# A change to a kernel

A Trainium2 kernel in Tile for eight cores. Each change is traced through the code before it is run; then its result is given, and at the end why.

## The inputs

From the reference program:

~~~python
D_MODEL = 1024
BATCH = 1
SEQ = 512
DEPTH = 1
N_META = 16
CHUNK = 128
PAD = CHUNK - N_META
RET_HEADS = 4
RET_DK = D_MODEL // RET_HEADS
RET_DV = 2 * RET_DK
SB_HEADS = D_MODEL // 64
SB_DH = 64
D_FF = -(-8 * D_MODEL // (3 * 256)) * 256
ROPE_BASE = 10000.0
NORM_EPS = 1e-6
GN_EPS = 1e-5
PROJ_SPLIT = (
    RET_HEADS * RET_DK,
    RET_HEADS * RET_DK,
    RET_HEADS * RET_DV,
    RET_HEADS * RET_DV,
    SB_HEADS * SB_DH,
    SB_HEADS * SB_DH,
    SB_HEADS * SB_DH,
    D_MODEL,
    D_MODEL,
)
PROJ_WIDTH = sum(PROJ_SPLIT)
kernel_name = "hybrid_retention_stickbreaking_block"
_drawn_inputs = setup_float32
def setup_float32(seed: int = 0) -> dict:
    key = jax.random.key(0)
    ks = jax.random.split(key, 12)
    f32 = jnp.float32
    nrm = lambda k, shape, fan: jax.random.normal(k, shape, f32) * (fan ** -0.5)
    gain = lambda k: 1.0 + 0.02 * jax.random.normal(k, (DEPTH, D_MODEL), f32)
    return {
        "x": jax.random.normal(ks[0], (BATCH, SEQ, D_MODEL), f32),
        "meta_tokens": jax.random.normal(ks[1], (N_META, D_MODEL), f32),
        "w_in": nrm(ks[2], (DEPTH, D_MODEL, PROJ_WIDTH), D_MODEL),
        "w_ret_out": nrm(ks[3], (DEPTH, RET_HEADS * RET_DV, D_MODEL), RET_HEADS * RET_DV),
        "w_sb_out": nrm(ks[4], (DEPTH, SB_HEADS * SB_DH, D_MODEL), SB_HEADS * SB_DH),
        "w_out": nrm(ks[5], (DEPTH, D_MODEL, D_MODEL), D_MODEL),
        "w_ffn_in": nrm(ks[6], (DEPTH, D_MODEL, 2 * D_FF), D_MODEL),
        "w_ffn_out": nrm(ks[7], (DEPTH, D_FF, D_MODEL), D_FF),
        "norm_mix_pre": gain(ks[8]),
        "norm_mix_post": gain(ks[9]),
        "norm_ffn_pre": gain(ks[10]),
        "norm_ffn_post": gain(ks[11]),
    }
def setup_float32(seed=0):
    import zlib
    import numpy as np
    out = dict(_drawn_inputs(seed))
    spreads = {}
    factors = {'norm_mix_post': 3.466, 'norm_ffn_pre': 3.518, 'norm_ffn_post': 4.904}
    for name, (base, spread) in spreads.items():
        noise = np.random.default_rng([zlib.crc32(name.encode()), seed]).standard_normal(out[name].shape)
        drawn = base * np.exp(spread * noise) if base else spread * noise
        out[name] = __import__('jax').numpy.asarray(drawn.astype(out[name].dtype))
    for name, factor in factors.items():
        out[name] = (out[name] * factor).astype(out[name].dtype)
    return out
def setup_inputs():
    return {k: jnp.asarray(v).astype(jnp.bfloat16) for k, v in setup_float32(0).items()}
~~~

## The kernel

This version passes the check below. Parts that the changes do not touch are left out, as marked.

~~~python
import numpy as np
import ml_dtypes
from concourse import mybir, bass
AF = mybir.ActivationFunctionType
ALU = mybir.AluOpType
BF = mybir.dt.bfloat16
F32 = mybir.dt.float32
ALL = [list(range(8))]
NEG = -1.0e30
def input_shard_spec():
    return {}
def _tables():
    bf = ml_dtypes.bfloat16
    half = 128
    inv = 10000.0 ** (-np.arange(half, dtype=np.float64) / half)
    pos = np.concatenate([np.arange(512) + 16, np.arange(16)]).astype(np.float64)
    ang = inv[:, None] * pos[None, :]
    rot = np.concatenate([np.cos(ang), np.sin(ang)], axis=1)
    decay = np.zeros((4, 128, 1024))
    s = np.arange(128)[:, None].astype(np.float64)
    t = np.arange(512)[None, :].astype(np.float64)
    for h in range(4):
# ... lines 23 to 35 left out
    mats = np.concatenate([ident, tri, ones, mask, trim, -1.0 * (seg(128) == 1), -1.0 * (seg(128) == 2), np.zeros((128, 64)), pair, quad], axis=1)
    return rot.astype(bf), decay.astype(bf), mats.astype(bf)
def kernel(tc, ins, outs):
# ... lines 39 to 42 left out
    mats_d = nc.inline_tensor(mats_np, name="mats_tab")
    pid = nc.sync.partition_id()
    head = pid // 2
    x, meta = ins["x"], ins["meta_tokens"]
    w_in = ins["w_in"]
    import contextlib
    with contextlib.ExitStack() as es:
        es.enter_context(tc.manual_schedule(engines={mybir.EngineType.PE, mybir.EngineType.Activation, mybir.EngineType.DVE, mybir.EngineType.Pool, mybir.EngineType.SP}))
        pool = es.enter_context(tc.sbuf_pool(name="sb", bufs=1))
        ps = es.enter_context(tc.psum_pool(name="ps", bufs=8))
        tags = {"th": "w_sq", "u": "w_sk", "sgx": "w_sk", "sgo": "w_sv", "yc": "w_sq", "kraw": "td", "uT": "graw", "sbr": "ysT",
                "xs": "t0", "h2allA": "t0", "h2allB": "t4", "w_rk": "t4", "w_rq": "t5", "aallA": "w_rv", "aallB": "w_rg", "w_fo1": "w_ro", "w_fo2": "w_so", "scr2": "hnT", "scr": "t5", "w_f": "spaT", "rallA": "t6", "rallB": "t7",
                "r1": "t6", "r2": "t7", "actA": "r3", "krc": "tb", "qrc": "tb", "krs": "tc", "qrs": "tc", "ysnd": "rot",
                "gt": "td", "msT": "sqT"}
        def T(shape, dt, name):
            return pool.tile(shape, dt, name=name, tag=tags.get(name, name))
        def P(shape=(128, 512), dt=F32):
            return ps.tile(list(shape), dt, name="bank", tag="bank")
        load = nc.sync.dma_start
        def after(ld, other):
            tc.add_manual_dep(ld.ins, other.ins.name, mybir.DependencyInfo(mybir.DependencyClass.Sync, mybir.DependencyReason.DATA), reason="load after exchange")
        mats = T([128, 8, 128], BF, "mats")
        xs = T([128, 4, 1024], BF, "xs")
        load(out=xs[:, 0, :], in_=x[0, 0:128, :])
        nc.scalar.dma_start(out=mats[:], in_=mats_d[:, :].rearrange("p (a b) -> p a b", a=8))
        for c in range(1, 4):
            load(out=xs[:, c, :], in_=x[0, 128 * c:128 * (c + 1), :])
        xm = T([48, 1024], BF, "xm")
        nc.gpsimd.memset(xm[:], 0.0)
        nc.scalar.dma_start(out=xm[0:16, :], in_=meta[:, :])
        nc.scalar.dma_start(out=xm[32:48, :], in_=meta[:, :])
        ident, tri, nones, mask = (mats[:, i, :] for i in range(4))
        trim = mats[:64, 4, 0:64]
        nonem = (mats[:, 4, 64:128], mats[:, 5, 0:64])
        gpre = T([128, 8], BF, "gpre")
        nc.scalar.dma_start(out=gpre[:], in_=ins["norm_mix_pre"][0, :].rearrange("(k p) -> p k", p=128))
        def wload(name, col0, n, mult):
            t = T([128, 8, n], BF, name)
            load(out=t[:], in_=w_in[0, :, bass.ds(mult * n + col0, n)].rearrange("(k p) c -> p k c", p=128))
            return t
        w_sq = wload("w_sq", 6144, 128, pid)
        w_sk = wload("w_sk", 7168, 128, pid)
        w_sv = wload("w_sv", 8192, 128, pid)
        w_rk = wload("w_rk", 1024, 256, head)
        w_rq = wload("w_rq", 0, 256, head)
        rot = T([128, 2, 528], BF, "rot")
        load(out=rot[:], in_=rot_d[:, :].rearrange("p (a t) -> p a t", a=2))
        w_rv = wload("w_rv", 2048, 256, pid)
        dec = T([128, 2, 512], BF, "dec")
        load(out=dec[:], in_=decay_d[bass.ds(head, 1), :, :].rearrange("o p (a t) -> p (o a) t", a=2))
        w_rg = wload("w_rg", 4096, 256, pid)
        w_ga = wload("w_ga", 9216, 128, pid)
        w_gb = wload("w_gb", 10240, 128, pid)
        xp = T([128, 512], BF, "xp")
        for h in range(2):
            load(out=xp[64 * h:64 * h + 64, :], in_=x[0, bass.ds(pid * 64, 64), 512 * h:512 * h + 512])
        xo = T([128, 2, 256], BF, "xo")
        gmp = T([128, 256], BF, "gmp")
        gfp = T([128, 256], BF, "gfp")
        for q in range(4):
            load(out=xo[32 * q:32 * q + 32, :, :], in_=x[0, bass.ds(pid * 64, 64), 256 * q:256 * q + 256].rearrange("(a t) c -> t a c", a=2))
            load(out=gmp[32 * q:32 * q + 32, :], in_=ins["norm_mix_post"][0:1, 256 * q:256 * q + 256].to_broadcast([32, 256]))
            load(out=gfp[32 * q:32 * q + 32, :], in_=ins["norm_ffn_post"][0:1, 256 * q:256 * q + 256].to_broadcast([32, 256]))
        gffn = T([128, 8], BF, "gffn")
        load(out=gffn[:], in_=ins["norm_ffn_pre"][0, :].rearrange("(k p) -> p k", p=128))
        w_so = T([128, 8, 1024], BF, "w_so")
        load(out=w_so[:], in_=ins["w_sb_out"][0].rearrange("(k p) c -> p k c", p=128))
        w_ro = T([128, 16, 1024], BF, "w_ro")
        load(out=w_ro[:, 0:8, :], in_=ins["w_ret_out"][0, 0:1024, :].rearrange("(k p) c -> p k c", p=128))
        w_o = T([128, 8, 1024], BF, "w_o")
        load(out=w_o[:], in_=ins["w_out"][0, :, :].rearrange("(k p) c -> p k c", p=128))
        wz = T([128, 512], BF, "wz")
        nc.vector.memset(wz[:], 0.0)
        def warm(n):
            b = P()
            for i in range(n):
                nc.tensor.matmul(b[:], lhsT=wz[:, 0:128], rhs=wz[:], start=i == 0, stop=i == n - 1)
        warm(8)
        nhalf = T([128, 8], F32, "nhalf")
        nc.gpsimd.memset(nhalf[:], -0.5)
        hnT = T([128, 8, 560], BF, "hnT")
        junk = T([128, 1024], BF, "junk")
        junk2 = T([128, 1024], BF, "junk2")
# ... lines 126 to 136 left out
        def square(eng, src, p, c):
            if eng == "a":
                nc.scalar.activation(junk[:p], src, AF.Square, accum_out=ssq[:p, c:c + 1])
            else:
                nc.vector.scalar_tensor_tensor(junk2[:p], src, 1.0, src, op0=ALU.mult, op1=ALU.mult, accum_out=ssq[:p, c:c + 1])
# ... lines 142 to 162 left out
        rs5 = T([128, 5], F32, "rs5")
        rsq = T([128, 5], F32, "rsq")
        nc.vector.tensor_scalar(ms5[:], ssq[:], 1.0 / 1024, 1e-6, op0=ALU.mult, op1=ALU.add)
        nc.gpsimd.tensor_tensor(rs5[:], ms5[:], nhalf[:, 0:5], op=ALU.pow)
        def projT(w, lo, with_meta=False):
            b = P()
            for k in range(8):
                nc.tensor.matmul(b[:], lhsT=w[:, k, lo:lo + 128], rhs=hnT[:, k, 0:512], start=k == 0, stop=k == 7)
            m = None
            if with_meta:
                m = P((128, 16))
                for k in range(8):
                    nc.tensor.matmul(m[:], lhsT=w[:, k, lo:lo + 128], rhs=hnT[:, k, 512:528], start=k == 0, stop=k == 7)
            return b, m
        def vproj(w, n, mm):
            per = 512 // n
            out = []
            for g in range(4 // per):
                b = P((128, per, n))
                for i in range(per):
                    c = g * per + i
                    for k in range(8):
                        nc.tensor.matmul(b[:, i, :], lhsT=hnT[:, k, 128 * c:128 * c + 128], rhs=w[:, k, :], start=k == 0, stop=k == 7)
                out.append(b)
            m = P((mm, n))
            for k in range(8):
                nc.tensor.matmul(m[:], lhsT=hnT[:, k, 512:512 + mm], rhs=w[:, k, :], start=k == 0, stop=k == 7)
            return out, m
        def pairproj(wa, wb):
            out = []
            for g in range(2):
                b = P((128, 4, 128))
                for i in range(4):
                    t0 = 64 * (4 * g + i)
                    for k in range(8):
                        for a, w in ((0, wa), (1, wb)):
                            nc.tensor.matmul(b[64 * a:64 * a + 64, i, :], lhsT=hnT[:, k, t0:t0 + 64], rhs=w(k), start=k == 0, stop=k == 7)
                out.append(b)
            return out
        def exchange(cc, n, dst, src, **pattern):
            i = cc.remote_dma_broadcast_einops(dst, src, remote_sem=cc.sems[n], **pattern)
            cc.wait_inc(cc.sems[n], i, acquire=[dst])
            return cc.last_trigger
        A2A = dict(rearrange="R p S f -> S p R f")
        ysall = T([128, 8, 64], BF, "ysall")
        gall = T([128, 8, 128], BF, "gall")
        yall = T([128, 8, 66], F32, "yall")
        tall = T([128, 8, 2, 64], BF, "tall")
        cm1 = tc.collective(replica_groups=ALL, shared_outs=[ysall[:], gall[:], yall[:], tall[:].rearrange("p r g f -> p r (g f)")], sems=4)
        cc1 = cm1.__enter__()
        bq, _ = projT(w_sq, 0)
        rsb = T([128, 512], F32, "rsb")
        br = P()
        bk, m = projT(w_sk, 0, True)
        for c in range(4):
            nc.tensor.matmul(br[:, 128 * c:128 * c + 128], lhsT=rs5[:, c:c + 1].to_broadcast([128, 128]), rhs=identf[:], start=True, stop=True)
        brm = P((128, 16))
        nc.tensor.matmul(brm[:], lhsT=rs5[:16, 4:5].to_broadcast([16, 128]), rhs=identf[:16, :16], start=True, stop=True)
        nc.scalar.activation(rsb[:], br[:], AF.Copy)
        rsbm = T([128, 16], F32, "rsbm")
        nc.scalar.activation(rsbm[:], brm[:], AF.Copy)
        nc.vector.tensor_tensor(rsq[:], rs5[:], rs5[:], op=ALU.mult)
        sqT = T([128, 512], BF, "sqT")
        nc.vector.scalar_tensor_tensor(sqT[:], bq[:], 0.125, rsb[:], op0=ALU.mult, op1=ALU.mult)
        skT = T([128, 512], BF, "skT")
        nc.vector.tensor_tensor(skT[:], bk[:], rsb[:], op=ALU.mult)
        skm = T([128, 64], BF, "skm")
        nc.gpsimd.memset(skm[:], 0.0)
        for h in range(2):
            nc.vector.tensor_tensor(skm[64 * h:64 * h + 64, 32 * h:32 * h + 16], m[64 * h:64 * h + 64, :], rsbm[64 * h:64 * h + 64, :], op=ALU.mult)
        sv = T([128, 5, 128], BF, "sv")
        nc.gpsimd.memset(sv[:, 0, :], 0.0)
        (bv,), m = vproj(w_sv, 128, 48)
        for c in range(4):
            nc.vector.tensor_scalar(sv[:, 1 + c, :], bv[:, c, :], rs5[:, c:c + 1], None, op0=ALU.mult)
        for h in range(2):
            nc.vector.tensor_scalar(sv[32 * h:32 * h + 16, 0, 64 * h:64 * h + 64], m[32 * h:32 * h + 16, 64 * h:64 * h + 64], rs5[32 * h:32 * h + 16, 4:5], None, op0=ALU.mult)
        def q0(j):
            return max(j - 1, 0) * 128
        def nrow(j):
            return 16 if j == 0 else 128
        banks = [[(0, 1, 0)], [(1, 1, 0)], [(0, 2, 0), (0, 4, 384)], [(1, 2, 0), (1, 4, 384)], [(0, 3, 0)], [(1, 3, 0)]]
        where = {(h, j): (i, lo) for i, bk in enumerate(banks) for h, j, lo in bk}
        wide = [512, 512, 512, 512, 256, 256]
        spaT = T([128, 14, 512], BF, "spaT")
        sp, aT = spaT[:, 0:7, :], spaT[:, 7:14, :]
        def view(t, h, j, lo, hi):
            i, c = where[h, j]
            return t[:, i, c + lo - q0(j):c + hi - q0(j)]
        def zmm(group, tiles, final):
            todo = [(t, e) for t, i in zip(tiles, group) for e in banks[i]]
            todo.sort(key=lambda te: te[1][2])
            for t, (h, j, lo) in todo:
                n = 512 - q0(j)
                k0 = 128 * (j - 1)
                nc.tensor.matmul(t[:, lo:lo + n], lhsT=skT[64 * h:64 * h + 64, k0:k0 + 128], rhs=sqT[64 * h:64 * h + 64, q0(j):512], start=lo == 0, stop=False)
            for t, (h, j, lo) in todo:
                nc.tensor.matmul(t[:, lo:lo + 128], lhsT=ident, rhs=mask, start=False, stop=final and (lo > 0 or j != 2))
        def soft(group):
            tiles = [P() for _ in group]
            zmm(group, tiles, True)
            for t, i in zip(tiles, group):
                nc.scalar.activation(sp[:, i, 0:wide[i]], t[:, 0:wide[i]], AF.Softplus)
        def zmeta(stop):
            t = P()
            nc.tensor.matmul(t[:64, :], lhsT=skm[:], rhs=sqT[:], start=True, stop=stop)
            return t
# ... lines 270 to 282 left out
        def attn(group):
            tiles = [P() for _ in group]
            zmm(group, tiles, False)
            for t, i in zip(tiles, group):
                for h, j, lo in banks[i]:
                    n = 512 - q0(j)
                    nc.tensor.matmul(t[:, lo:lo + n], lhsT=tri, rhs=sp[:, i, lo:lo + n], start=False, stop=j == 4)
                    if j < 4:
                        src, t0 = {1: (r2, 128), 2: (r3, 256), 3: (None, 384)}[j]
                        rhs = view(sp, h, 4, 384, 512) if src is None else src[:, h, t0:512]
                        nc.tensor.matmul(t[:, lo + t0 - q0(j):lo + n], lhsT=nones, rhs=rhs, start=False, stop=j != 2)
                nc.scalar.activation(aT[:, i, 0:wide[i]], t[:, 0:wide[i]], AF.Exp)
        def attn_meta():
            t = zmeta(False)
            nc.tensor.matmul(t[:64, :], lhsT=trim, rhs=sp[:64, 6, :], start=False, stop=False)
            for h in range(2):
                nc.tensor.matmul(t[:64, :], lhsT=nonem[h], rhs=r1[:, h, :], start=False, stop=h == 1)
            nc.scalar.activation(aT[:64, 6, :], t[:64, :], AF.Exp)
        kraw = T([128, 2, 528], BF, "kraw")
        qraw = T([128, 2, 512], BF, "qraw")
        def rkp(i):
            b, m = projT(w_rk, 128 * i, True)
            nc.scalar.activation(kraw[:, i, 0:512], b[:], AF.Copy)
            nc.vector.tensor_copy(kraw[:, i, 512:528], m[:])
        def rqp(i):
            b, _ = projT(w_rq, 128 * i)
            nc.scalar.activation(qraw[:, i, :], b[:], AF.Copy)
        def rotate(raw, n, name):
            tcos = T([128, 2, n], BF, name + "c")
            tsin = T([128, 2, n], BF, name + "s")
            o = T([128, 2, 640 if n > 512 else n], BF, name)
            if n > 512:
                nc.gpsimd.memset(o[:, :, 528:640], 0.0)
            nc.vector.tensor_tensor(tcos[:], raw[:], rot[:, 0:1, 0:n].to_broadcast([128, 2, n]), op=ALU.mult)
            nc.vector.tensor_tensor(tsin[:], raw[:], rot[:, 1:2, 0:n].to_broadcast([128, 2, n]), op=ALU.mult)
            nc.vector.tensor_tensor(o[:, 0, 0:n], tcos[:, 0, :], tsin[:, 1, :], op=ALU.subtract)
            nc.vector.tensor_tensor(o[:, 1, 0:n], tcos[:, 1, :], tsin[:, 0, :], op=ALU.add)
            return o
        sso, mso, rso, r2o, rho, c4o = (T([128, 1], F32, n) for n in ("sso", "mso", "rso", "r2o", "rho", "c4o"))
        sq2 = T([128, 2], F32, "sq2")
        csum = T([128, 2], F32, "csum")
        nc.vector.scalar_tensor_tensor(junk2[:, 0:512], xp[:], 1.0, xp[:], op0=ALU.mult, op1=ALU.mult, accum_out=sso[:])
        for a in range(2):
            nc.vector.scalar_tensor_tensor(junk2[:, 0:256], xo[:, a, :], 1.0, xo[:, a, :], op0=ALU.mult, op1=ALU.mult, accum_out=sq2[:, a:a + 1])
        def own_norm():
            bo = P((128, 4))
            nc.tensor.matmul(bo[:, 0:1], lhsT=pairm[:], rhs=sso[:], start=True, stop=True)
            nc.tensor.matmul(bo[:, 2:4], lhsT=quadm[:], rhs=sq2[:], start=True, stop=True)
            nc.vector.tensor_scalar(mso[:], bo[:, 0:1], 1.0 / 1024, 1e-6, op0=ALU.mult, op1=ALU.add)
            nc.vector.tensor_scalar(csum[:], bo[:, 2:4], 1024e-6, None, op0=ALU.add)
            nc.gpsimd.tensor_tensor(rso[:], mso[:], nhalf[:, 0:1], op=ALU.pow)
            nc.vector.tensor_tensor(r2o[:], rso[:], rso[:], op=ALU.mult)
            nc.vector.tensor_scalar(rho[:], rso[:], 0.5, None, op0=ALU.mult)
            nc.vector.tensor_scalar(c4o[:], r2o[:], 4.0, None, op0=ALU.mult)
        rkp(0)
        rkp(1)
        kr = rotate(kraw, 528, "kr")
        attn((0, 1, 2, 3))
        rqp(0)
        attn((4, 5))
        attn_meta()
        own_norm()
        rqp(1)
        qr = rotate(qraw, 512, "qr")
        rv = T([128, 5, 256], BF, "rv")
        bvs, m = vproj(w_rv, 256, 16)
        for g in range(2):
            nc.vector.tensor_copy(rv[:, 1 + 2 * g:3 + 2 * g, :], bvs[g][:])
        nc.gpsimd.memset(rv[:, 0, :], 0.0)
        nc.vector.tensor_copy(rv[:16, 0, :], m[:])
        yb = P()
        nc.tensor.matmul(yb[:], lhsT=sv[:64, 0, :], rhs=aT[:64, 6, :], start=True, stop=False)
        for j in (1, 2, 3, 4):
            for h in range(2):
                nc.tensor.matmul(yb[64 * h:64 * h + 64, q0(j):512], lhsT=sv[:, j, 64 * h:64 * h + 64],
                                 rhs=view(aT, h, j, q0(j), 512), start=False, stop=j == 4)
        ysT = T([128, 512], BF, "ysT")
        nc.vector.tensor_copy(ysT[:], yb[:])
        exchange(cc1, 0, ysall[:], ysT[:].rearrange("p (s f) -> p s f", s=8), **A2A)
        graw = T([128, 8, 128], BF, "graw")
        for g, b in enumerate(pairproj(lambda k: w_rg[:, k, 0:128], lambda k: w_rg[:, k, 128:256])):
            nc.scalar.activation(graw[:, 4 * g:4 * g + 4, :], b[:], AF.Copy)
        g_sent = exchange(cc1, 1, gall[:], graw[:], **A2A)
        after(load(out=w_ro[:, 8:16, :], in_=ins["w_ret_out"][0, 1024:2048, :].rearrange("(k p) c -> p k c", p=128)), g_sent)
        slot = {0: (0, 0), 1: (1, 0), 2: (2, 0), 4: (2, 384), 3: (3, 0)}
        sc = T([128, 4, 512], BF, "sc")
        for bk in range(4):
            bank = P()
            for j in (jj for jj in (0, 1, 2, 4, 3) if slot[jj][0] == bk):
                lo, n = slot[j][1], 512 - q0(j)
                k0 = 512 if j == 0 else 128 * (j - 1)
                for i in range(2):
                    nc.tensor.matmul(bank[:, lo:lo + n], lhsT=kr[:, i, k0:k0 + 128], rhs=qr[:, i, q0(j):512], start=i == 0, stop=i == 1)
            for j in (jj for jj in (0, 1, 2, 4, 3) if slot[jj][0] == bk):
                lo, n = slot[j][1], 512 - q0(j)
                d = dec[:, 1, :] if j == 0 else dec[:, 0, 0:n]
                nc.vector.scalar_tensor_tensor(sc[:, bk, lo:lo + n], bank[:, lo:lo + n], rsq[:, (j + 4) % 5:(j + 4) % 5 + 1], d, op0=ALU.mult, op1=ALU.mult)
        ysnd = T([128, 8, 66], F32, "ysnd")
        ysv = ysnd[:].rearrange("p s f -> p (s f)").bitcast(BF).rearrange("p (s f) -> p s f", s=8)
        for g in range(4):
            bank = P((128, 2, 128))
            for ii in range(2):
                b8 = 2 * g + ii
                last = b8 // 2 + 1
                for j in range(last + 1):
                    lo = slot[j][1] + 64 * b8 - q0(j)
                    for e in range(2):
                        nc.tensor.matmul(bank[64 * e:64 * e + 64, ii, :], lhsT=sc[:, slot[j][0], lo:lo + 64], rhs=rv[:, j, 128 * e:128 * e + 128], start=j == 0, stop=j == last)
            for ii in range(2):
                b8 = 2 * g + ii
                st = ysnd[:, b8, 64:66]
                nc.vector.tensor_scalar(ysv[:, b8, 0:128], bank[:, ii, :], 1.0, 0.0, op0=ALU.mult, op1=ALU.add, accum_out=st[:, 0:1])
                nc.scalar.activation(junk[:, 0:128], bank[:, ii, :], AF.Square, accum_out=st[:, 1:2])
        yav = yall[:].rearrange("p s f -> p (s f)").bitcast(BF).rearrange("p (s f) -> p s f", s=8)
        y_sent = exchange(cc1, 2, yall[:], ysnd[:], **A2A)
        w_f = T([128, 2, 8, 352], BF, "w_f")
        w_fa, w_fb = w_f[:, 0], w_f[:, 1]
        after(load(out=w_fa, in_=ins["w_ffn_in"][0, :, bass.ds(pid * 352, 352)].rearrange("(k p) c -> p k c", p=128)), y_sent)
        after(load(out=w_fb, in_=ins["w_ffn_in"][0, :, bass.ds(pid * 352 + 2816, 352)].rearrange("(k p) c -> p k c", p=128)), y_sent)
        w_fo = []
        wf = ins["w_ffn_out"][0].rearrange("(r q) c -> q r c", q=352)
        th = T([128, 8, 128], BF, "th")
        sgx = T([128, 8, 128], BF, "sgx")
        sgo = T([128, 8, 128], BF, "sgo")
        nc.scalar.activation(th[:], gall[:], AF.Tanh, scale=rho[:, 0:1])
        nc.vector.tensor_scalar(sgx[:], gall[:], r2o[:, 0:1], None, op0=ALU.mult)
        nc.vector.scalar_tensor_tensor(sgo[:], th[:], 1.0, sgx[:], op0=ALU.add, op1=ALU.mult)
        traw = T([128, 8, 2, 64], BF, "traw")
        gt = T([128, 512], F32, "gt")
        bg, _ = projT(w_ga, 0)
        nc.vector.tensor_tensor(gt[:], bg[:], rsb[:], op=ALU.mult)
        nc.scalar.activation(traw[:, :, 0, :], gt[:].rearrange("p (s f) -> p s f", s=8), AF.Tanh, scale=0.5)
        bgb, _ = projT(w_gb, 0)
        bst = P((128, 4, 2))
        stv = yall[:, :, 64:66].rearrange("p (h q) f -> p q h f", q=2)
        for q in range(2):
            nc.tensor.matmul(bst[:], lhsT=pairm[:], rhs=stv[:, q], start=q == 0, stop=q == 1)
        mv = T([128, 4, 2], F32, "mv")
        m2 = T([128, 4], F32, "m2")
# ... lines 422 to 425 left out
        u = T([128, 8, 128], BF, "u")
        nc.vector.tensor_scalar(mv[:], bst[:], 1.0 / 512, None, op0=ALU.mult)
        nc.vector.scalar_tensor_tensor(m2[:], mv[:, :, 0], c4o[:, 0:1], mv[:, :, 0], op0=ALU.mult, op1=ALU.mult)
        nc.vector.scalar_tensor_tensor(var[:], mv[:, :, 1], c4o[:, 0:1], m2[:], op0=ALU.mult, op1=ALU.subtract)
        nc.vector.tensor_scalar(v4[:], var[:], 0.0, 4e-5, op0=ALU.max, op1=ALU.add)
        nc.gpsimd.tensor_tensor(rs4[:], v4[:], nhalf[:, 0:4], op=ALU.pow)
# ... lines 432 to 444 left out
        h2all, aall, rall = [], [], []
# ... lines 446 to 450 left out
        cc2 = cm2.__enter__()
        w_fo.append(T([128, 8, 1024], BF, "w_fo0"))
        after(load(out=w_fo[0][:], in_=wf[0:128]), t_sent)
        pt = P((128, 8, 128), BF)
        uT = T([128, 8, 128], BF, "uT")
        for r in range(8):
            nc.tensor.transpose(pt[:, r, :], u[:, r, :], ident)
        nc.vector.tensor_copy(uT[:, 0:4, :], pt[:, 0:4, :])
        nc.scalar.activation(uT[:, 4:8, :], pt[:, 4:8, :], AF.Copy)
        sbr = T([128, 512], BF, "sbr")
        nc.scalar.activation(sbr[:], bs[:], AF.Copy)
        pts_ = P((128, 4, 128), BF)
        msT = T([128, 8, 64], BF, "msT")
        for j in range(4):
            nc.tensor.transpose(pts_[:, j, :], sbr[:, 128 * j:128 * j + 128], ident)
        for h in range(2):
            nc.vector.scalar_tensor_tensor(msT[:, 4 * h:4 * h + 4, :], tall[:, 4 * h:4 * h + 4, 1, :], 1.0, pts_[:, :, 64 * h:64 * h + 64], op0=ALU.add, op1=ALU.mult)
        scr = T([128, 8, 256], BF, "scr")
        scr2 = T([128, 16, 256], BF, "scr2")
        def ro_part(b, a, ks):
            for k in ks:
                for q in range(4):
                    nc.tensor.matmul(b[32 * q:32 * q + 32, :], lhsT=uT[:, k // 2, 64 * (k % 2) + 32 * a:64 * (k % 2) + 32 * a + 32],
                                     rhs=w_ro[:, k, 256 * q:256 * q + 256], start=k == 0, stop=k == 15, tile_position=(0, 32 * q))
        def merge(b, a, n):
            rb = scr[:, a, :]
            nc.scalar.activation(rb, b[:], AF.Copy)
            pt = P((128, 2, 128), BF)
            for j in range(2):
                nc.tensor.transpose(pt[:, j, :], rb[:, 128 * j:128 * j + 128], ident)
            mr = scr[:, 2 + a, :].rearrange("p (k t) -> p k t", t=32)
            mT = scr[:, 4 + a, :].rearrange("p (k t) -> p k t", t=32)
            for j in range(2):
                nc.vector.scalar_tensor_tensor(mr.rearrange("p (q j) t -> p j q t", j=2)[:, j], tall[:, :, 0, 32 * a:32 * a + 32].rearrange("p (q j) t -> p j q t", j=2)[:, j], 1.0,
                                               pt[:, j, :].rearrange("p (q t) -> p q t", q=4), op0=ALU.add, op1=ALU.mult)
            nc.vector.tensor_tensor(mT, mr, msT[:, :, 32 * a:32 * a + 32], op=ALU.add)
            return mT
        def wo(mT):
            b = P((128, 256))
            for k in range(8):
                for q in range(4):
                    nc.tensor.matmul(b[32 * q:32 * q + 32, :], lhsT=mT[:, k, :], rhs=w_o[:, k, 256 * q:256 * q + 256], start=k == 0, stop=k == 7, tile_position=(0, 32 * q))
            return b
        class Half:
            def __init__(self, a):
                self.a, self.n = a, "AB"[a]
                self.st = T([128, 3], F32, "st" + self.n)
                self.tmp = T([128, 256], F32, "tmp" + self.n)
                self.h1 = T([128, 256], F32, "h1" + self.n)
                self.sm = [T([128, 1], F32, f"sm{i}{self.n}") for i in range(7)]
            def sums(self, b):
                nc.scalar.activation(junk[:, 0:256], b[:], AF.Square, accum_out=self.st[:, 0:1])
                nc.vector.tensor_tensor(self.tmp[:], b[:], gmp[:], op=ALU.mult)
                nc.scalar.activation(junk[:, 256:512], self.tmp[:], AF.Square, accum_out=self.st[:, 1:2])
                nc.vector.scalar_tensor_tensor(junk2[:, 0:256], self.tmp[:], 2.0, xo[:, self.a, :], op0=ALU.mult, op1=ALU.mult, accum_out=self.st[:, 2:3])
            def quad(self):
                self.q = P((128, 3))
                nc.tensor.matmul(self.q[:], lhsT=quadm[:], rhs=self.st[:], start=True, stop=True)
            def rstd(self):
                nc.vector.tensor_scalar(self.sm[0][:], self.q[:, 0:1], 1.0 / 1024, 4e-6, op0=ALU.mult, op1=ALU.add)
                nc.gpsimd.tensor_tensor(self.sm[1][:], self.sm[0][:], nhalf[:, 0:1], op=ALU.pow)
            def second(self):
                rs = self.sm[1][:, 0:1]
                nc.vector.tensor_copy(self.sm[6][:], self.q[:, 2:3])
                nc.vector.scalar_tensor_tensor(self.sm[2][:], self.q[:, 1:2], rs, self.sm[6][:], op0=ALU.mult, op1=ALU.add)
                nc.vector.scalar_tensor_tensor(self.sm[3][:], self.sm[2][:], rs, csum[:, self.a:self.a + 1], op0=ALU.mult, op1=ALU.add)
                nc.vector.tensor_scalar(self.sm[4][:], self.sm[3][:], 1.0 / 1024, 1e-6, op0=ALU.mult, op1=ALU.max)
                nc.gpsimd.tensor_tensor(self.sm[5][:], self.sm[4][:], nhalf[:, 0:1], op=ALU.pow)
                nc.vector.scalar_tensor_tensor(self.h1[:], self.tmp[:], rs, xo[:, self.a, :], op0=ALU.mult, op1=ALU.add)
            def normed(self):
                self.hn = scr[:, 6 + self.a, :]
                nc.vector.tensor_scalar(self.hn, self.h1[:], self.sm[5][:, 0:1], None, op0=ALU.mult)
            def spread(self):
                pt = P((128, 2, 128), BF)
                for j in range(2):
                    nc.tensor.transpose(pt[:, j, :], self.hn[:, 128 * j:128 * j + 128], ident)
                h2T = scr2[:, self.a, :].rearrange("p (k t) -> p k t", t=32)
                for j in range(2):
                    nc.vector.tensor_tensor(h2T.rearrange("p (q j) t -> p j q t", j=2)[:, j], pt[:, j, :].rearrange("p (q t) -> p q t", q=4),
                                            gffn[:].rearrange("p (q j) -> p j q", j=2)[:, j].unsqueeze(2).to_broadcast([128, 4, 32]), op=ALU.mult)
                return exchange(cc2, self.a, h2all[self.a][:], h2T, repeat="R p k f -> S p R k f")
            def ffn(self, b3):
                if b3 == 0:
                    self.act = T([128, 3, 256], BF, "act" + self.n)
                    self.tha, self.sa = scr2[:, 4 + 3 * self.a:7 + 3 * self.a, :], scr2[:, 10 + 3 * self.a:13 + 3 * self.a, :]
                    nc.gpsimd.memset(self.act[96:128, 2, :], 0.0)
                n = 128 if b3 < 2 else 96
                b = P((128, 2, 256))
                for i, w in enumerate((w_fa, w_fb)):
                    for k in range(8):
                        nc.tensor.matmul(b[:n, i, :], lhsT=w[:, k, 128 * b3:128 * b3 + n], rhs=h2all[self.a][:, :, k, :], start=k == 0, stop=k == 7)
                nc.scalar.activation(self.tha[:n, b3, :], b[:n, 0, :], AF.Tanh, scale=0.5)
                nc.vector.scalar_tensor_tensor(self.sa[:n, b3, :], self.tha[:n, b3, :], 1.0, b[:n, 0, :], op0=ALU.add, op1=ALU.mult)
                nc.vector.tensor_tensor(self.act[:n, b3, :], self.sa[:n, b3, :], b[:n, 1, :], op=ALU.mult)
                if b3 == 2:
                    exchange(cc2, 2 + self.a, aall[self.a][:], self.act[:].rearrange("p b (s f) -> p b s f", s=8), rearrange="R p b S f -> S p R b f")
            def ffn_out(self):
                self.fo = P((128, 256))
                for b3 in range(3):
                    n = 128 if b3 < 2 else 96
                    for r in range(8):
                        for q in range(4):
                            nc.tensor.matmul(self.fo[32 * q:32 * q + 32, :], lhsT=aall[self.a][:n, r, b3, :], rhs=w_fo[b3][:n, r, 256 * q:256 * q + 256],
                                             start=r == 0 and b3 == 0, stop=r == 7 and b3 == 2, tile_position=(0, 32 * q))
            def last_sums(self):
                nc.scalar.activation(junk[:, 0:256], self.fo[:], AF.Square, accum_out=self.st[:, 0:1])
                nc.vector.tensor_tensor(self.tmp[:], self.fo[:], gfp[:], op=ALU.mult)
            def last(self):
                self.q = P((128, 1))
                nc.tensor.matmul(self.q[:], lhsT=quadm[:], rhs=self.st[:, 0:1], start=True, stop=True)
                self.rstd()
                res = scr2[:, 2 + self.a, :]
                nc.vector.scalar_tensor_tensor(res, self.tmp[:], self.sm[1][:, 0:1], self.h1[:], op0=ALU.mult, op1=ALU.add)
                exchange(cc2, 4 + self.a, rall[self.a][:], res, repeat="R p f -> S p R f")
            def store(self):
                ov = outs[0][0].rearrange("(r a t) (q c) -> a q t r c", a=2, t=32, q=4)[self.a]
                for q in range(4):
                    load(out=ov[q], in_=rall[self.a][32 * q:32 * q + 32, :, :])
        A, B = Half(0), Half(1)
        bA = P((128, 256))
        bB = P((128, 256))
        ro_part(bA, 0, range(16))
        ro_part(bB, 1, range(8))
        mA = merge(bA, 0, "A")
        ro_part(bB, 1, range(8, 16))
        wA = wo(mA)
        mB = merge(bB, 1, "B")
        A.sums(wA)
        A.quad()
        A.rstd()
        wB = wo(mB)
        B.sums(wB)
        A.second()
        B.quad()
        B.rstd()
        A.normed()
        hA = A.spread()
        w_fo.append(T([128, 8, 1024], BF, "w_fo1"))
        after(load(out=w_fo[1][:], in_=wf[128:256]), hA)
        B.second()
        B.normed()
        hB = B.spread()
        w_fo.append(T([128, 8, 1024], BF, "w_fo2"))
        after(load(out=w_fo[2][:96], in_=wf[256:352]), hB)
        for b3 in range(3):
            A.ffn(b3)
        for b3 in range(3):
            B.ffn(b3)
        A.ffn_out()
        A.last_sums()
        A.last()
        B.ffn_out()
        A.store()
        B.last_sums()
        B.last()
        cm2.__exit__(None, None, None)
        B.store()
~~~

## The check

Each version is built for the chip and then run in the instruction-level simulator with its race detector on. The run must end, and the outputs must be finite and agree with the reference within bounds. A version can fail by a data race, a semaphore race, a deadlock, NaN or inf, wrong values, a read of memory that it has not written, or a refusal by the build. The simulator fills memory that was never written with NaN and refuses most reads of bytes that still belong to an earlier tile. Tile gives a tile its slot at its first write; tiles of one tag take their slots in the order in which the code first writes them, while other ready work may be reordered; a deadlock over slots is found when the kernel is built. The race detector takes semaphore waits and drains, with what follows from them, as order. Queue order serves between TensorE's matmuls and transposes, except in the row-tile case below; on another engine it does not order a compute instruction's write after an earlier compute instruction's read, whatever the distance. It also counts as data races, when nothing orders them, two engines on one PSUM bank and 32-partition quadrant, reads included; two matmuls from different row tiles of one tiling mode into one bank and quadrant; and two Pool instructions in which different Q7 cores both read or both write the same 16 partitions, the cores being counted from each operand's start partition. A wait on an engine's compute instruction covers its earlier compute instructions. Most reads of SBUF or PSUM bytes last written under another tensor's name are refused, padding included.

## Change 1, to the kernel above

~~~diff
--- before.py
+++ after.py
@@ -64,7 +64,7 @@
         mats = T([128, 8, 128], BF, "mats")
         xs = T([128, 4, 1024], BF, "xs")
         load(out=xs[:, 0, :], in_=x[0, 0:128, :])
-        nc.scalar.dma_start(out=mats[:], in_=mats_d[:, :].rearrange("p (a b) -> p a b", a=8))
+        nc.scalar.dma_start(out=mats[:, 0, :], in_=mats_d[:, 0:128])
         for c in range(1, 4):
             load(out=xs[:, c, :], in_=x[0, 128 * c:128 * (c + 1), :])
         xm = T([48, 1024], BF, "xm")
@@ -80,8 +80,11 @@
             t = T([128, 8, n], BF, name)
             load(out=t[:], in_=w_in[0, :, bass.ds(mult * n + col0, n)].rearrange("(k p) c -> p k c", p=128))
             return t
-        w_sq = wload("w_sq", 6144, 128, pid)
+        w_sq = T([128, 8, 128], BF, "w_sq")
+        for a in range(2):
+            load(out=w_sq[:, 4 * a:4 * a + 4, :], in_=w_in[0, 512 * a:512 * a + 512, bass.ds(pid * 128 + 6144, 128)].rearrange("(k p) c -> p k c", p=128))
         w_sk = wload("w_sk", 7168, 128, pid)
+        load(out=mats[:, 1:8, :], in_=mats_d[:, 128:1024].rearrange("p (a b) -> p a b", a=7))
         w_sv = wload("w_sv", 8192, 128, pid)
         w_rk = wload("w_rk", 1024, 256, head)
         w_rq = wload("w_rq", 0, 256, head)
@@ -91,8 +94,10 @@
         dec = T([128, 2, 512], BF, "dec")
         load(out=dec[:], in_=decay_d[bass.ds(head, 1), :, :].rearrange("o p (a t) -> p (o a) t", a=2))
         w_rg = wload("w_rg", 4096, 256, pid)
-        w_ga = wload("w_ga", 9216, 128, pid)
-        w_gb = wload("w_gb", 10240, 128, pid)
+        w_g = T([128, 8, 256], BF, "w_g")
+        load(out=w_g[:], in_=w_in[0, :, bass.ds(pid % 2 * 1024 + pid // 2 * 256 + 9216, 256)].rearrange("(k p) c -> p k c", p=128))
+        w_so = T([128, 8, 1024], BF, "w_so")
+        load(out=w_so[:], in_=ins["w_sb_out"][0].rearrange("(k p) c -> p k c", p=128))
         xp = T([128, 512], BF, "xp")
         for h in range(2):
             load(out=xp[64 * h:64 * h + 64, :], in_=x[0, bass.ds(pid * 64, 64), 512 * h:512 * h + 512])
@@ -105,8 +110,6 @@
             load(out=gfp[32 * q:32 * q + 32, :], in_=ins["norm_ffn_post"][0:1, 256 * q:256 * q + 256].to_broadcast([32, 256]))
         gffn = T([128, 8], BF, "gffn")
         load(out=gffn[:], in_=ins["norm_ffn_pre"][0, :].rearrange("(k p) -> p k", p=128))
-        w_so = T([128, 8, 1024], BF, "w_so")
-        load(out=w_so[:], in_=ins["w_sb_out"][0].rearrange("(k p) c -> p k c", p=128))
         w_ro = T([128, 16, 1024], BF, "w_ro")
         load(out=w_ro[:, 0:8, :], in_=ins["w_ret_out"][0, 0:1024, :].rearrange("(k p) c -> p k c", p=128))
         w_o = T([128, 8, 1024], BF, "w_o")
@@ -214,6 +217,7 @@
         rsb = T([128, 512], F32, "rsb")
         br = P()
         bk, m = projT(w_sk, 0, True)
+        (bv,), msv = vproj(w_sv, 128, 48)
         for c in range(4):
             nc.tensor.matmul(br[:, 128 * c:128 * c + 128], lhsT=rs5[:, c:c + 1].to_broadcast([128, 128]), rhs=identf[:], start=True, stop=True)
         brm = P((128, 16))
@@ -232,11 +236,32 @@
             nc.vector.tensor_tensor(skm[64 * h:64 * h + 64, 32 * h:32 * h + 16], m[64 * h:64 * h + 64, :], rsbm[64 * h:64 * h + 64, :], op=ALU.mult)
         sv = T([128, 5, 128], BF, "sv")
         nc.gpsimd.memset(sv[:, 0, :], 0.0)
-        (bv,), m = vproj(w_sv, 128, 48)
         for c in range(4):
             nc.vector.tensor_scalar(sv[:, 1 + c, :], bv[:, c, :], rs5[:, c:c + 1], None, op0=ALU.mult)
         for h in range(2):
-            nc.vector.tensor_scalar(sv[32 * h:32 * h + 16, 0, 64 * h:64 * h + 64], m[32 * h:32 * h + 16, 64 * h:64 * h + 64], rs5[32 * h:32 * h + 16, 4:5], None, op0=ALU.mult)
+            nc.vector.tensor_scalar(sv[32 * h:32 * h + 16, 0, 64 * h:64 * h + 64], msv[32 * h:32 * h + 16, 64 * h:64 * h + 64], rs5[32 * h:32 * h + 16, 4:5], None, op0=ALU.mult)
+        kraw = T([128, 2, 528], BF, "kraw")
+        qraw = T([128, 2, 512], BF, "qraw")
+        def rkp(i):
+            b, m = projT(w_rk, 128 * i, True)
+            nc.scalar.activation(kraw[:, i, 0:512], b[:], AF.Copy)
+            nc.vector.tensor_copy(kraw[:, i, 512:528], m[:])
+        def rqp(i):
+            b, _ = projT(w_rq, 128 * i)
+            nc.scalar.activation(qraw[:, i, :], b[:], AF.Copy)
+        def rotate(raw, n, name):
+            tcos = T([128, 2, n], BF, name + "c")
+            tsin = T([128, 2, n], BF, name + "s")
+            o = T([128, 2, 640 if n > 512 else n], BF, name)
+            if n > 512:
+                nc.gpsimd.memset(o[:, :, 528:640], 0.0)
+            nc.vector.tensor_tensor(tcos[:], raw[:], rot[:, 0:1, 0:n].to_broadcast([128, 2, n]), op=ALU.mult)
+            nc.vector.tensor_tensor(tsin[:], raw[:], rot[:, 1:2, 0:n].to_broadcast([128, 2, n]), op=ALU.mult)
+            nc.vector.tensor_tensor(o[:, 0, 0:n], tcos[:, 0, :], tsin[:, 1, :], op=ALU.subtract)
+            nc.vector.tensor_tensor(o[:, 1, 0:n], tcos[:, 1, :], tsin[:, 0, :], op=ALU.add)
+            return o
+        rkp(0)
+        rkp(1)
         def q0(j):
             return max(j - 1, 0) * 128
         def nrow(j):
@@ -298,33 +323,13 @@
             for h in range(2):
                 nc.tensor.matmul(t[:64, :], lhsT=nonem[h], rhs=r1[:, h, :], start=False, stop=h == 1)
             nc.scalar.activation(aT[:64, 6, :], t[:64, :], AF.Exp)
-        kraw = T([128, 2, 528], BF, "kraw")
-        qraw = T([128, 2, 512], BF, "qraw")
-        def rkp(i):
-            b, m = projT(w_rk, 128 * i, True)
-            nc.scalar.activation(kraw[:, i, 0:512], b[:], AF.Copy)
-            nc.vector.tensor_copy(kraw[:, i, 512:528], m[:])
-        def rqp(i):
-            b, _ = projT(w_rq, 128 * i)
-            nc.scalar.activation(qraw[:, i, :], b[:], AF.Copy)
-        def rotate(raw, n, name):
-            tcos = T([128, 2, n], BF, name + "c")
-            tsin = T([128, 2, n], BF, name + "s")
-            o = T([128, 2, 640 if n > 512 else n], BF, name)
-            if n > 512:
-                nc.gpsimd.memset(o[:, :, 528:640], 0.0)
-            nc.vector.tensor_tensor(tcos[:], raw[:], rot[:, 0:1, 0:n].to_broadcast([128, 2, n]), op=ALU.mult)
-            nc.vector.tensor_tensor(tsin[:], raw[:], rot[:, 1:2, 0:n].to_broadcast([128, 2, n]), op=ALU.mult)
-            nc.vector.tensor_tensor(o[:, 0, 0:n], tcos[:, 0, :], tsin[:, 1, :], op=ALU.subtract)
-            nc.vector.tensor_tensor(o[:, 1, 0:n], tcos[:, 1, :], tsin[:, 0, :], op=ALU.add)
-            return o
         sso, mso, rso, r2o, rho, c4o = (T([128, 1], F32, n) for n in ("sso", "mso", "rso", "r2o", "rho", "c4o"))
         sq2 = T([128, 2], F32, "sq2")
         csum = T([128, 2], F32, "csum")
-        nc.vector.scalar_tensor_tensor(junk2[:, 0:512], xp[:], 1.0, xp[:], op0=ALU.mult, op1=ALU.mult, accum_out=sso[:])
-        for a in range(2):
-            nc.vector.scalar_tensor_tensor(junk2[:, 0:256], xo[:, a, :], 1.0, xo[:, a, :], op0=ALU.mult, op1=ALU.mult, accum_out=sq2[:, a:a + 1])
         def own_norm():
+            nc.vector.scalar_tensor_tensor(junk2[:, 0:512], xp[:], 1.0, xp[:], op0=ALU.mult, op1=ALU.mult, accum_out=sso[:])
+            for a in range(2):
+                nc.vector.scalar_tensor_tensor(junk2[:, 0:256], xo[:, a, :], 1.0, xo[:, a, :], op0=ALU.mult, op1=ALU.mult, accum_out=sq2[:, a:a + 1])
             bo = P((128, 4))
             nc.tensor.matmul(bo[:, 0:1], lhsT=pairm[:], rhs=sso[:], start=True, stop=True)
             nc.tensor.matmul(bo[:, 2:4], lhsT=quadm[:], rhs=sq2[:], start=True, stop=True)
@@ -334,9 +339,13 @@
             nc.vector.tensor_tensor(r2o[:], rso[:], rso[:], op=ALU.mult)
             nc.vector.tensor_scalar(rho[:], rso[:], 0.5, None, op0=ALU.mult)
             nc.vector.tensor_scalar(c4o[:], r2o[:], 4.0, None, op0=ALU.mult)
-        rkp(0)
-        rkp(1)
         kr = rotate(kraw, 528, "kr")
+        rv = T([128, 5, 256], BF, "rv")
+        bvs, m = vproj(w_rv, 256, 16)
+        for g in range(2):
+            nc.vector.tensor_copy(rv[:, 1 + 2 * g:3 + 2 * g, :], bvs[g][:])
+        nc.gpsimd.memset(rv[:, 0, :], 0.0)
+        nc.vector.tensor_copy(rv[:16, 0, :], m[:])
         attn((0, 1, 2, 3))
         rqp(0)
         attn((4, 5))
@@ -344,12 +353,11 @@
         own_norm()
         rqp(1)
         qr = rotate(qraw, 512, "qr")
-        rv = T([128, 5, 256], BF, "rv")
-        bvs, m = vproj(w_rv, 256, 16)
-        for g in range(2):
-            nc.vector.tensor_copy(rv[:, 1 + 2 * g:3 + 2 * g, :], bvs[g][:])
-        nc.gpsimd.memset(rv[:, 0, :], 0.0)
-        nc.vector.tensor_copy(rv[:16, 0, :], m[:])
+        graw = T([128, 8, 128], BF, "graw")
+        for g, b in enumerate(pairproj(lambda k: w_rg[:, k, 0:128], lambda k: w_rg[:, k, 128:256])):
+            nc.scalar.activation(graw[:, 4 * g:4 * g + 4, :], b[:], AF.Copy)
+        g_sent = exchange(cc1, 1, gall[:], graw[:], **A2A)
+        after(load(out=w_ro[:, 8:16, :], in_=ins["w_ret_out"][0, 1024:2048, :].rearrange("(k p) c -> p k c", p=128)), g_sent)
         yb = P()
         nc.tensor.matmul(yb[:], lhsT=sv[:64, 0, :], rhs=aT[:64, 6, :], start=True, stop=False)
         for j in (1, 2, 3, 4):
@@ -359,11 +367,6 @@
         ysT = T([128, 512], BF, "ysT")
         nc.vector.tensor_copy(ysT[:], yb[:])
         exchange(cc1, 0, ysall[:], ysT[:].rearrange("p (s f) -> p s f", s=8), **A2A)
-        graw = T([128, 8, 128], BF, "graw")
-        for g, b in enumerate(pairproj(lambda k: w_rg[:, k, 0:128], lambda k: w_rg[:, k, 128:256])):
-            nc.scalar.activation(graw[:, 4 * g:4 * g + 4, :], b[:], AF.Copy)
-        g_sent = exchange(cc1, 1, gall[:], graw[:], **A2A)
-        after(load(out=w_ro[:, 8:16, :], in_=ins["w_ret_out"][0, 1024:2048, :].rearrange("(k p) c -> p k c", p=128)), g_sent)
         slot = {0: (0, 0), 1: (1, 0), 2: (2, 0), 4: (2, 384), 3: (3, 0)}
         sc = T([128, 4, 512], BF, "sc")
         for bk in range(4):
@@ -377,6 +380,11 @@
                 lo, n = slot[j][1], 512 - q0(j)
                 d = dec[:, 1, :] if j == 0 else dec[:, 0, 0:n]
                 nc.vector.scalar_tensor_tensor(sc[:, bk, lo:lo + n], bank[:, lo:lo + n], rsq[:, (j + 4) % 5:(j + 4) % 5 + 1], d, op0=ALU.mult, op1=ALU.mult)
+        th = T([128, 8, 128], BF, "th")
+        sgx = T([128, 8, 128], BF, "sgx")
+        sgo = T([128, 8, 128], BF, "sgo")
+        nc.scalar.activation(th[:], gall[:], AF.Tanh, scale=rho[:, 0:1])
+        nc.gpsimd.tensor_scalar(sgx[:], gall[:], r2o[:, 0:1], None, op0=ALU.mult)
         ysnd = T([128, 8, 66], F32, "ysnd")
         ysv = ysnd[:].rearrange("p s f -> p (s f)").bitcast(BF).rearrange("p (s f) -> p s f", s=8)
         for g in range(4):
@@ -401,18 +409,13 @@
         after(load(out=w_fb, in_=ins["w_ffn_in"][0, :, bass.ds(pid * 352 + 2816, 352)].rearrange("(k p) c -> p k c", p=128)), y_sent)
         w_fo = []
         wf = ins["w_ffn_out"][0].rearrange("(r q) c -> q r c", q=352)
-        th = T([128, 8, 128], BF, "th")
-        sgx = T([128, 8, 128], BF, "sgx")
-        sgo = T([128, 8, 128], BF, "sgo")
-        nc.scalar.activation(th[:], gall[:], AF.Tanh, scale=rho[:, 0:1])
-        nc.vector.tensor_scalar(sgx[:], gall[:], r2o[:, 0:1], None, op0=ALU.mult)
         nc.vector.scalar_tensor_tensor(sgo[:], th[:], 1.0, sgx[:], op0=ALU.add, op1=ALU.mult)
         traw = T([128, 8, 2, 64], BF, "traw")
         gt = T([128, 512], F32, "gt")
-        bg, _ = projT(w_ga, 0)
+        bg, _ = projT(w_g, 0)
         nc.vector.tensor_tensor(gt[:], bg[:], rsb[:], op=ALU.mult)
         nc.scalar.activation(traw[:, :, 0, :], gt[:].rearrange("p (s f) -> p s f", s=8), AF.Tanh, scale=0.5)
-        bgb, _ = projT(w_gb, 0)
+        bgb, _ = projT(w_g, 128)
         bst = P((128, 4, 2))
         stv = yall[:, :, 64:66].rearrange("p (h q) f -> p q h f", q=2)
         for q in range(2):
@@ -464,7 +467,8 @@
         for j in range(4):
             nc.tensor.transpose(pts_[:, j, :], sbr[:, 128 * j:128 * j + 128], ident)
         for h in range(2):
-            nc.vector.scalar_tensor_tensor(msT[:, 4 * h:4 * h + 4, :], tall[:, 4 * h:4 * h + 4, 1, :], 1.0, pts_[:, :, 64 * h:64 * h + 64], op0=ALU.add, op1=ALU.mult)
+            nc.vector.scalar_tensor_tensor(msT[:, 4 * h:4 * h + 4, :].rearrange("p (q j) t -> p q j t", j=2), tall[:, 4 * h + 1:4 * h + 4:2, :, :], 1.0,
+                                           pts_[:, :, 64 * h:64 * h + 64].rearrange("p (q j) t -> p q j t", j=2), op0=ALU.add, op1=ALU.mult)
         scr = T([128, 8, 256], BF, "scr")
         scr2 = T([128, 16, 256], BF, "scr2")
         def ro_part(b, a, ks):
@@ -481,7 +485,7 @@
             mr = scr[:, 2 + a, :].rearrange("p (k t) -> p k t", t=32)
             mT = scr[:, 4 + a, :].rearrange("p (k t) -> p k t", t=32)
             for j in range(2):
-                nc.vector.scalar_tensor_tensor(mr.rearrange("p (q j) t -> p j q t", j=2)[:, j], tall[:, :, 0, 32 * a:32 * a + 32].rearrange("p (q j) t -> p j q t", j=2)[:, j], 1.0,
+                nc.vector.scalar_tensor_tensor(mr.rearrange("p (q j) t -> p j q t", j=2)[:, j], tall[:, 0:8:2, j, 32 * a:32 * a + 32], 1.0,
                                                pt[:, j, :].rearrange("p (q t) -> p q t", q=4), op0=ALU.add, op1=ALU.mult)
             nc.vector.tensor_tensor(mT, mr, msT[:, :, 32 * a:32 * a + 32], op=ALU.add)
             return mT
@@ -543,10 +547,11 @@
                 nc.vector.scalar_tensor_tensor(self.sa[:n, b3, :], self.tha[:n, b3, :], 1.0, b[:n, 0, :], op0=ALU.add, op1=ALU.mult)
                 nc.vector.tensor_tensor(self.act[:n, b3, :], self.sa[:n, b3, :], b[:n, 1, :], op=ALU.mult)
                 if b3 == 2:
-                    exchange(cc2, 2 + self.a, aall[self.a][:], self.act[:].rearrange("p b (s f) -> p b s f", s=8), rearrange="R p b S f -> S p R b f")
-            def ffn_out(self):
-                self.fo = P((128, 256))
-                for b3 in range(3):
+                    return exchange(cc2, 2 + self.a, aall[self.a][:], self.act[:].rearrange("p b (s f) -> p b s f", s=8), rearrange="R p b S f -> S p R b f")
+            def ffn_out(self, b3s):
+                if 0 in b3s:
+                    self.fo = P((128, 256))
+                for b3 in b3s:
                     n = 128 if b3 < 2 else 96
                     for r in range(8):
                         for q in range(4):
@@ -561,11 +566,13 @@
                 self.rstd()
                 res = scr2[:, 2 + self.a, :]
                 nc.vector.scalar_tensor_tensor(res, self.tmp[:], self.sm[1][:, 0:1], self.h1[:], op0=ALU.mult, op1=ALU.add)
-                exchange(cc2, 4 + self.a, rall[self.a][:], res, repeat="R p f -> S p R f")
-            def store(self):
+                return exchange(cc2, 4 + self.a, rall[self.a][:], res, repeat="R p f -> S p R f")
+            def store(self, other=None):
                 ov = outs[0][0].rearrange("(r a t) (q c) -> a q t r c", a=2, t=32, q=4)[self.a]
                 for q in range(4):
-                    load(out=ov[q], in_=rall[self.a][32 * q:32 * q + 32, :, :])
+                    d = load(out=ov[q], in_=rall[self.a][32 * q:32 * q + 32, :, :])
+                    if other is not None:
+                        after(d, other)
         A, B = Half(0), Half(1)
         bA = P((128, 256))
         bB = P((128, 256))
@@ -578,30 +585,34 @@
         A.sums(wA)
         A.quad()
         A.rstd()
+        A.second()
         wB = wo(mB)
+        warm(2)
         B.sums(wB)
-        A.second()
+        A.normed()
+        hA = A.spread()
         B.quad()
         B.rstd()
-        A.normed()
-        hA = A.spread()
+        warm(4)
         w_fo.append(T([128, 8, 1024], BF, "w_fo1"))
         after(load(out=w_fo[1][:], in_=wf[128:256]), hA)
         B.second()
         B.normed()
         hB = B.spread()
+        hB = B.spread()
+        for b3 in range(3):
+            aA = A.ffn(b3)
         w_fo.append(T([128, 8, 1024], BF, "w_fo2"))
-        after(load(out=w_fo[2][:96], in_=wf[256:352]), hB)
-        for b3 in range(3):
-            A.ffn(b3)
+        after(load(out=w_fo[2][:96], in_=wf[256:352]), aA)
         for b3 in range(3):
             B.ffn(b3)
-        A.ffn_out()
+        A.ffn_out(range(3))
         A.last_sums()
+        B.ffn_out(range(1))
         A.last()
-        B.ffn_out()
-        A.store()
+        B.ffn_out(range(1, 3))
         B.last_sums()
-        B.last()
+        rB = B.last()
         cm2.__exit__(None, None, None)
+        A.store(rB)
         B.store()
~~~

### Trace

1. The diff in order.
 - `mats` arrives as two loads, block 0 on ACT and blocks 1 to 7 on SP. `w_sq` arrives as two loads.
 - `w_ga`/`w_gb` become one `w_g` [128, 8, 256] at column `pid % 2 * 1024 + pid // 2 * 256 + 9216`. The `w_so` load moves earlier.
 - `vproj(w_sv…)` moves before `br`, and its meta bank is renamed `msv`.
 - `kraw`, `qraw`, `rkp`, `rqp`, `rotate` and the two `rkp` calls move earlier. The sums of `xp`, `xo` move into `own_norm`.
 - The `rv` block moves before `attn`. The `graw` exchange (`cc1.sems[1]`) moves before the `ysT` exchange (`cc1.sems[0]`).
 - `th`, `sgx` move before `ysnd`, and `sgx` goes to Pool. The gate projections read `w_g` at 0 and 128.
 - `msT` and `merge` index `tall` by parity.
 - `ffn` and `last` return a trigger, `ffn_out` takes a range, `store` takes `other`.
 - The tail is reordered, with `warm(2)`, `warm(4)`, `w_fo2` after `aA`, and two lines `hB = B.spread()`.

2. `mats` and `w_sq`. Columns 0:128 fill block 0; 128:1024 is 896 = 7 × 128, blocks 1 to 7. For `w_sq`, a=0 takes rows 0:512 into k 0..3 and a=1 rows 512:1024 into k 4..7. Every byte is written under its own name before its reader. Closed.

3. `w_g` bounds and space. pid 0: 9216. pid 3: 1024 + 256 + 9216 = 10496. pid 7: 1024 + 768 + 9216 = 11008, ending at 11264. PROJ_WIDTH = 2048 + 4096 + 3072 + 2048 = 11264, so the last access ends exactly at the edge. Space: 8 × 256 × 2 = 4096 bytes, equal to the two former tiles of 2048.

4. Do the gate readers agree with this layout? An even core r = 2q holds 256 retention gate columns from 256q, so g = j is feature block 2q + j. An odd core r = 2q + 1 holds the other gate's blocks 2q + j. `merge` reads `tall[:, 0:8:2, j, …]`, shape [128, 4, 32], into `mr` block 2q + j: correct. `msT` with h=0 reads r = 1, 3 for blocks 0..3; h=1 reads r = 5, 7 for blocks 4..7; `pts_` index 2q + j splits the same way. Each instruction has one PSUM input. The line that writes `traw[:, :, 1, :]` is left out; no printed line contradicts the layout.

5. PSUM after the `vproj` move. First writes are `bq`, `bk`, `m`, `bv`, `msv`, `br`, `brm`: seven tiles in 8 banks. `rkp(0)` needs two more; the second waits for an early bank. `bq` is released by the `sqT` instruction, which needs `rsb` from `br`, already issued. No cycle. `msv` keeps the `skm` meta bank and the `sv` meta bank apart.

6. Tags of moved tiles. `kraw` (tag td) still precedes `gt`. `th` (w_sq) still precedes `yc`, after the `w_sq` matmuls. `sgx` (w_sk) precedes `u`. `graw` precedes `uT`, and `ysT` precedes `sbr`. `ysnd` (rot) follows both rotations. The order on each tag is preserved.

7. `sgx` on Pool: is it legal? `gall`, `r2o` and `sgx` are all SBUF, and the Trainium skill's PSUM page only bars Pool from PSUM. `gall` is acquired by the wait on `cc1.sems[1]`. `r2o` and `rho` come from `own_norm`, earlier in code. Could `th` on ACT block `ysnd` for ever? It waits for every core's `graw` send, and each core issues that send before its own `th`. Closed.

8. `own_norm` writes `sso` and `sq2` just before their matmuls, so the moved sums are in time.

9. `ffn_out` split. `A.ffn_out(range(3))` is complete. `B.ffn_out(range(1))` allocates `fo` and starts with r=0, b3=0; `range(1, 3)` has no 0, so it keeps the tile and stops at r=7, b3=2. Between them `A.last` writes another bank. `warm` writes only its own tile.

10. The tail loads: `w_fo2` waits for `aA`, returned by the b3=2 call, the last of the loop, so it is not None. `store(rB)` has a trigger too. `A.store` reads `rallA`, acquired in `A.last`.

11. The doubled line. After `B.normed()` come two calls of `hB = B.spread()`. Each runs `exchange(cc2, self.a, h2all[self.a][:], h2T, repeat=…)` with a = 1. Each sends to all eight cores with `remote_sem=cc.sems[1]`, then runs `cc.wait_inc(cc.sems[1], i, acquire=[dst])`. Every other index 0, 2, 3, 4, 5 of `cc2` is used once.

12. Values: is it harmless? The second `h2T` is computed from the same `self.hn` and `gffn`, so the bytes are equal. The later `B.ffn` follows both waits. Wrong values are not expected.

13. Can the first wait be met by second-round increments? Call one sender's contribution to `cc2.sems[1]` one unit. Round one gives 8 units on each receiver, round two 8 more. Receiver 0 waits for 8. Suppose core 1's send has landed at 0 and core 2's has not. Core 1 may pass its own first wait, since core 2's write into core 1 can land before its write into core 0. Core 1 then transposes again and sends round two. Core 0 counts units from 0, 1, 3, 4, 5, 6, 7 plus core 1's second: 8 units, with core 2's first still missing. Between the two `spread` calls nothing makes core 1 learn that core 0 passed its first wait. The Trainium skill's DMA page describes the same arithmetic for two DMAs in flight sharing one semaphore: a later one fills the count of an earlier one.

14. Is a data race met first? The second `h2T` write follows the first send's read of `scr2` through the tracked dependence. At the receiver both rounds write the same slice of `h2allB`, with no reader between them. Whether the sender's completion wait orders those two remote writes is not shown by the printed lines. It is possible but less certain than step 13. A deadlock is not suggested, since counts sent and awaited are equal.

15. Weighing: all other hunks close. The riskiest of them is the `tall` parity indexing, closed by the matching column formula of `w_g`. The doubled `B.spread()` reuses `cc2.sems[1]` with no cross-core order between rounds, so a semaphore race is expected. A data race on `h2allB` ranks second.

Verdict before the run: it fails with a semaphore race (chance of passing: 4 in 100).

### Result

The version failed with a data race.

~~~text
concourse.bass_interp.WorkerRaceCondition: Worker process crashed during simulation: 1 (exit code 1), 2 (exit code 1), 4 (exit code 1), 5 (exit code 1), 6 (exit code 1), 7 (exit code 1), 8 (exit code 1)
Worker 1 raised bass_rust.RaceCondition: Multi-core race on h2allB_930: prior op issued by core 2, current op issued by core 2 (detected on core 0)
WRITE(h2allB_930) without proper synchronization with prior op WRITE(h2allB_930) that updates collective_5_88 to 4, but this WRITE only waited on collective_5_88 >= 0.
Prior Instruction I-1243 :  PL RemoteDMABroadcastHostgenTriggerAnt wait:S[DVE_88]>=112 out=[dt.bfloat16@h2allB_930_set:[[2048, 128], [1, 2048]]] in=[dt.bfloat16@scr2_960_set+256:[[4096, 128], [1, 256]]] contiguous_bytes=512 remote_sem=106 remote_sem_name=collective_5_88 local_sem_update=SyncUpdate(sync_type='semaphore', id=124, ant_name='DMAHOSTGEN3_88', update_mode='sem-add-imm', update_value=16, update_reg=None) src_stride_d=0 src_stride_i=262144 src_stride_j=0 dst_stride_s=512 dst_stride_i=262144 dst_stride_j=0 dim_i=128 dim_j=1 dst_shared=False cce=0 cce_dtype=0 replica_group_size=8 port_p [cut]
Current Instruction I-1250 :  PL RemoteDMABroadcastHostgenTriggerAnt wait:S[DVE_88]>=114 out=[dt.bfloat16@h2allB_930_set:[[2048, 128], [1, 2048]]] in=[dt.bfloat16@scr2_960_set+256:[[4096, 128], [1, 256]]] contiguous_bytes=512 remote_sem=106 remote_sem_name=collective_5_88 local_sem_update=SyncUpdate(sync_type='semaphore', id=121, ant_name='DMAHOSTGEN0_88', update_mode='sem-add-imm', update_value=16, update_reg=None) src_stride_d=0 src_stride_i=262144 src_stride_j=0 dst_stride_s=512 dst_stride_i=262144 dst_stride_j=0 dim_i=128 dim_j=1 dst_shared=False cce=0 cce_dtype=0 replica_group_size=8 port [cut]
Prior Instruction Traceback:
File "kernel.py", line 601, in kernel
hB = B.spread()
File "kernel.py", line 535, in spread
return exchange(cc2, self.a, h2all[self.a][:], h2T, repeat="R p k f -> S p R k f")
~~~

## Trying a fix

Steps 11 and 14 found this fault, step 14 ranking it second: the doubled `hB = B.spread()`. Prior I-1243 and current I-1250 both write `h2allB_930` from core 2, seen on core 0; the current one waited on `collective_5_88` only >= 0. The patch removes the second call.

~~~diff
--- before.py
+++ after.py
@@ -600,5 +600,4 @@
         B.normed()
         hB = B.spread()
-        hB = B.spread()
         for b3 in range(3):
             aA = A.ffn(b3)
~~~

With one call, `cc2.sems[1]` receives one round of sends, 2 from each of eight cores, and `h2allB` has one remote write per sender, so neither the data race nor the semaphore race of the doubled round remains. `hB` then has no reader, which is harmless. The risk is a second fault in the reordered hunks, such as `store(rB)` after the collective closes, the `tall` parity against the left-out `traw` line, or the space total. The trace closes most of these. Chance of passing: 88 in 100.

The patched version passed the check.

The run confirms that the doubled call was the only fault that this check finds; the patched version was not run on a chip. The patch cures the fault: each sender writes its slice of `h2allB` once, with no wait added. It gives up only a repeated send of the same bytes and keeps the rest of change 1. Those hunks passed together, and no run tested one alone.

## Why change 1 failed

The rule comes from the message: a remote write over another instruction's earlier remote write must be ordered after it on the receiver. Before the change one call of `B.spread()` made each sender the single writer of its slice, so no such order was needed.

On a chip the two pushes would leave the same values in either order, so only the checker objects; not run.

The trace in hindsight. Step 11 found the right line. Step 13 led to the expected semaphore race, and the message reports a data race. `cc.wait_inc(cc.sems[n], i, acquire=[dst])` executes nothing by default and holds this core's later accesses to `h2allB`. The first read of `h2allB` is in `B.ffn`, after both calls, where both rounds are counted: 16 per round, 32 in all.

Step 14 held the reported fault but called it less certain than step 13; the ranking as second, and the expected semaphore race that was not reported, stand in step 15. Step 14 noted that both rounds write the same slice "with no reader between them", then left open whether a completion wait at the sender orders the two writes. The second `h2T` write reuses the slice of `scr2` that the first send reads, and the second trigger waits for that write. The message shows that the detector does not count this as order on core 0.

Step 12 was right that the bytes are equal.

To carry over. When an exchange is issued twice into one destination, ask first what orders the second remote write after the first on the receiver. A `wait_inc` with `acquire=` gives no such order by itself: by default it holds this core's later accesses to its own buffer, and it counts arrivals at this core, not at the other receivers.
